# A change to a kernel

A Trainium2 kernel in raw Bass. Each change is traced through the code before it is run; then its result is given, and at the end why.

## The inputs

From the reference program:

~~~python
D_MODEL = 1024
BATCH = 1
SEQ = 512
DEPTH = 2
CHUNK = 64
Q_BLOCK = 128
HEAD_DIM = 64
N_HEADS_DIFF = 4
DIFF_V_DIM = 2 * HEAD_DIM
N_HEADS_SB = 8
N_HEADS_FOX = 8
W_DIFF = N_HEADS_DIFF * DIFF_V_DIM
W_SB = N_HEADS_SB * HEAD_DIM
W_FOX = N_HEADS_FOX * HEAD_DIM
D_MIX = W_DIFF + W_SB + W_FOX
ROT_DIM = HEAD_DIM // 4
ROPE_THETA = 500000.0
NORM_EPS = 1e-6
IN_SPLITS = [W_DIFF, W_DIFF, W_DIFF, W_DIFF,
             W_SB, W_SB, W_SB, W_SB,
             W_FOX, W_FOX, W_FOX, W_FOX,
             N_HEADS_FOX]
D_IN = sum(IN_SPLITS)
DEPTH_2 = 1
D_RNN = 1024
N_LRU_BLOCKS = 16
LRU_BLOCK = D_RNN // N_LRU_BLOCKS
CONV_WIDTH = 4
LRU_C = 8.0
ATTN_GROUPS = ((128, 1), (512, 4), (2048, 16))
N_GROUPS = len(ATTN_GROUPS)
HEADS_PER_GROUP = 4
HEAD_DIM_2 = 128
ATTN_WIDTH = N_GROUPS * HEADS_PER_GROUP * HEAD_DIM_2
ATTN_OUT_WIDTH = HEADS_PER_GROUP * HEAD_DIM_2
ROPE_DIM = HEAD_DIM_2 // 4
N_BRANCHES = 2
D_FF = ((8 * D_MODEL // 3 + 255) // 256) * 256
EPS = 1e-6
def setup_inputs(seed=0):
    out = dict(first_inputs(seed))
    for name, value in second_inputs(seed + 1).items():
        if name != "x":
            out[name + "_2"] = value
    return out
def setup_inputs(seed=0):
    import zlib
    import numpy as np
    out = dict(_drawn_inputs(seed))
    spreads = {}
    factors = {'diff_subln': 2.907,
     'pre_mix_norm_2': 3.445,
     'b_rg_2': 38.574,
     'b_ig_2': 27.355,
     'post_mix_norm_2': 5.13,
     'pre_ffn_norm_2': 12.353,
     'post_ffn_norm_2': 55.121,
     'conv_b_2': 4.478}
    for name, (base, spread) in spreads.items():
        noise = np.random.default_rng([zlib.crc32(name.encode()), seed]).standard_normal(out[name].shape)
        drawn = base * np.exp(spread * noise) if base else spread * noise
        out[name] = __import__('jax').numpy.asarray(drawn.astype(out[name].dtype))
    for name, factor in factors.items():
        out[name] = (out[name] * factor).astype(out[name].dtype)
    return out
~~~

## The kernel

This version passes the check below. Parts that the changes do not touch are left out, as marked.

~~~python
import math
import numpy as np
import concourse.bass as bass
from concourse import mybir
S, D, P = 512, 1024, 128
TT, DC = S // P, D // P
DEPTH, HD = 2, 64
KINDS = ("diff", "sb", "fox")
ROT1, ROT2 = 16, 32
H2, G2 = 4, 3
D_FF = 2816
FC = D_FF // P
NEG = -1e30
EPS = 1e-6
BC = 2
COLS = 512
RING = 4
LAM_INIT = [0.8 - 0.6 * math.exp(-0.3 * l) for l in range(DEPTH)]
HEADS_AT = {"diff": (10, 13, 16, 18), "sb": (11, 13, 16, 18), "fox": (12, 14, 16, 18), "dil": (8, 13, 17, 18)}
ATT_STEPS = 19
NORM_CHUNKS = (range(DC // 2), range(DC // 2, DC))
LRU_EARLY = 7
S0, S1, BT, BO = 4, 5, 6, 7
MASKS = ("causal", "strict", "chunk", "prev", "mod4d", "mod4", "mod16d", "mod16")
def plan():
    groups, steps, blocks = [], [], []
    def dense(tag, rows, orient, **more):
        g = dict(tag=tag, n=rows // BC, orient=orient, index=len(groups), first=len(blocks), **more)
        groups.append(g)
        out = []
        for k in range(g["n"]):
            out.append(("block", len(blocks), len(groups) - 1, k, (0, 1, 2, 3)))
            blocks.append((len(groups) - 1, k))
        out.append(("drain", len(groups) - 1))
        return out
# ... lines 36 to 49 left out
    def tile_by_tile(dense_steps):
        *rest, one, two, drain = dense_steps
        return rest + [blk[:4] + ((j,),) for j in range(4) for blk in (one, two)] + [drain]
    def attention(l, kind):
        return [("att", l, kind, n, part) for n in range(ATT_STEPS) for part in range(2)]
    def project(tag, l, ki, m=0):
        turn = KINDS[ki] == "diff" and tag == "qk"
        out = dense(tag, DC, "tok" if turn or tag == "v" else "feat", l=l, kind=KINDS[ki], ki=ki, m=m)
        return out + ([("rope", len(groups) - 1)] if turn else [])
    def output(l, ki):
        return [st for m in range(2) for st in dense("o", 4, "tok", l=l, kind=KINDS[ki], ki=ki, m=m)]
# ... lines 61 to 67 left out
        for ki, kind in enumerate(KINDS):
# ... lines 69 to 130 left out
    def take(key, bank, signal=True):
        use[key] = (bank, used[bank], full[bank] + 1 if signal else None)
        used[bank] += 1
        full[bank] += 1 if signal else 0
    marks, count = {}, {}
    def mark(name, key):
        count[name] = count.get(name, 0) + 1
        marks[name, key] = count[name]
# ... lines 139 to 195 left out
def unit_maps(kind):
    return range(3 if kind == "dil" else 2)
def value_maps(kind):
    return {"diff": range(1), "dil": range(3)}.get(kind, range(2))
STEPS, GROUPS, BLOCKS, USE, MARKS = plan()
NB = len(BLOCKS)
def build(nc, x, wstream, w_ff, f_bias, lam_vec, subln, gains, post_gains, masks, ident_in, sel_in, rope1, positions,
          inv_freq, conv_w, conv_b, w_gates, b_gates, lru_lambda, x_spill, out):
    f32, f32r, bf16, i32 = mybir.dt.float32, mybir.dt.float32r, mybir.dt.bfloat16, mybir.dt.int32
    ALU, ACT, AX = mybir.AluOpType, mybir.ActivationFunctionType, mybir.AxisListType
    cursor = [(nc.sbuf_base + 63) // 64 * 64]
    def at(name, shape, dt, offset=None):
        size = int(np.prod(shape[1:])) * mybir.dt.size(dt)
        if offset is None:
            offset = cursor[0]
            cursor[0] += (size + 63) // 64 * 64
        return nc.alloc_sbuf_tensor_at(name, list(shape), dt, offset=offset)
    x_res = at("x_res", [P, TT, D], f32)
    vhl = at("vhl", [P, TT, 8, 2, HD], f32r, cursor[0] - TT * D * 4)
    mix = x_res[:, :, :].rearrange("p t (a s) -> p (t a) s", s=S)
    act_at = cursor[0]
# ... lines 217 to 236 left out
    gate = at("gate", [P, 4, S], f32)
    q_dup = at("q_dup", [P, 4, 2, S], f32r)
    q_low = at("q_low", [P, 4, 2, S], f32r)
    k_hl = at("k_hl", [P, 4, 2, S], f32r)
# ... lines 241 to 244 left out
    wff_hl = at("wff_hl", [P, 2, DC, 8], f32r)
    lv = at("lv", [P, DEPTH, 4, HD], f32)
    lru_am = at("lru_am", [P, DC, 2, S], f32, arena)
    lru_hl = at("lru_hl", [P, DC, 2, S], f32r, arena)
    PAD = 4
# ... lines 250 to 255 left out
    hid_hl = at("hid_hl", [P, FC, 2, S], f32r, arena)
    cursor[0] = max(cursor[0], arena + FC * 2 * S * 4)
    mask_b = at("mask_b", [P, len(MASKS) + 1, P], bf16)
    ident = at("ident", [P, P], f32)
    sel = at("sel", [P, 8], f32)
    y_sq = at("y_sq", [P, P], f32)
    ones = at("ones", [P, 1], f32)
    zero = at("zero", [P, 1], f32)
    eps = at("eps", [P, 1], f32)
    g_pre = at("g_pre", [P, 4, DC], f32)
    g_post = at("g_post", [P, D], f32)
    fb = at("fb", [8, DEPTH], f32)
    sub_g = at("sub_g", [P, DEPTH], f32)
    rope_1 = at("rope_1", [P, 2, TT, ROT1 // 2], f32)
    rope_2 = at("rope_2", [P, 2, TT, ROT2 // 2], f32)
    ang = at("ang", [P, TT, ROT2 // 2], f32)
    red = at("red", [P, 2, TT, ROT2 // 2], f32)
    turns = at("turns", [P, 2, TT, ROT2 // 2], f32)
    posi = at("posi", [P, TT], i32)
    posf = at("posf", [P, TT], f32)
    invf = at("invf", [P, ROT2 // 2], f32)
    cw = at("cw", [P, DC, 4], f32)
    cb = at("cb", [P, DC], f32)
    wg = probs[:, 0:4, :].rearrange("p a (b n) -> p (a b) n", n=P)
    bg = at("bg", [P, 2, DC], f32)
    lam8 = at("lam8", [P, 3, DC], f32)
    stat = at("stat", [P, 64], f32)
    sums = at("sums", [P, 2, 4], f32)
    nmax = at("nmax", [P, 2, 4], f32)
    rinv = at("rinv", [P, 4, 2], f32)
    lam = at("lam", [P, 8], f32)
    bank = [nc.alloc_psum_tensor(f"bank{i}", [P, S], f32) for i in range(8)]
    s_high_done = nc.alloc_semaphore("high_done")
    s_low_done = nc.alloc_semaphore("low_done")
    s_block_used = nc.alloc_semaphore("block_used")
    s_consts = nc.alloc_semaphore("consts")
    s_first = nc.alloc_semaphore("first")
    s_dve_step = nc.alloc_semaphore("dve_step")
    s_act_step = nc.alloc_semaphore("act_step")
    s_rows_max = nc.alloc_semaphore("rows_max")
    s_sticks = nc.alloc_semaphore("sticks")
    s_qk_high = nc.alloc_semaphore("qk_high")
    s_v_high = nc.alloc_semaphore("v_high")
    s_p_high = nc.alloc_semaphore("p_high")
    s_soft = nc.alloc_semaphore("soft")
    s_pv_done = nc.alloc_semaphore("pv_done")
    s_rms = nc.alloc_semaphore("rms")
    s_y_high = nc.alloc_semaphore("y_high")
    s_y_low = nc.alloc_semaphore("y_low")
    x_in = [nc.alloc_semaphore(f"x_in{t}") for t in range(TT)]
    s_x_new = nc.alloc_semaphore("x_new")
    s_h_scale = nc.alloc_semaphore("h_scale")
    s_h_rows = nc.alloc_semaphore("h_rows")
    s_norm_high = nc.alloc_semaphore("norm_high")
    s_gain_in = nc.alloc_semaphore("gain_in")
    s_roped = nc.alloc_semaphore("roped")
    s_ff_split = nc.alloc_semaphore("ff_split")
    s_ff_log = nc.alloc_semaphore("ff_log")
    s_ck_ready = nc.alloc_semaphore("ck_ready")
    s_lam_dots = nc.alloc_semaphore("lam_dots")
    s_lam_exp = nc.alloc_semaphore("lam_exp")
    s_spilled = nc.alloc_semaphore("spilled")
    s_wg_in = nc.alloc_semaphore("wg_in")
    s_conv_done = nc.alloc_semaphore("conv_done")
    s_ix_done = nc.alloc_semaphore("ix_done")
    s_exp_done = nc.alloc_semaphore("exp_done")
    s_am_done = nc.alloc_semaphore("am_done")
    s_mult_done = nc.alloc_semaphore("mult_done")
    s_lru_val = nc.alloc_semaphore("lru_val")
    s_lru_high = nc.alloc_semaphore("lru_high")
    s_lru_low = nc.alloc_semaphore("lru_low")
    s_lam_log = nc.alloc_semaphore("lam_log")
    s_lam8_ready = nc.alloc_semaphore("lam8_ready")
    s_ang_ready = nc.alloc_semaphore("ang_ready")
    s_sin_done = nc.alloc_semaphore("sin_done")
    s_mix_high = nc.alloc_semaphore("mix_high")
    s_mix_low = nc.alloc_semaphore("mix_low")
    s_hid_val = nc.alloc_semaphore("hid_val")
    s_hid_high = nc.alloc_semaphore("hid_high")
    s_hid_low = nc.alloc_semaphore("hid_low")
    s_x_back = nc.alloc_semaphore("x_back")
    s_stored = nc.alloc_semaphore("stored")
    s_y_scale = nc.alloc_semaphore("y_scale")
    s_setup = nc.alloc_semaphore("setup")
    loaded = [nc.alloc_semaphore(f"loaded{i}") for i in range(RING)]
    bank_full = [nc.alloc_semaphore(f"bank_full{i}") for i in range(8)]
    bank_free = [nc.alloc_semaphore(f"bank_free{i}") for i in range(8)]
    def full(key):
        return bank_full[USE[key][0]], USE[key][2]
    def drained(key):
        return bank_free[USE[key][0]], USE[key][1] + 1
    def earlier(key):
        return bank_free[USE[key][0]], USE[key][1]
    def tile_full(g, j):
        if j < 3:
            return full(("dense", g, j))
        return s_block_used, GROUPS[g]["first"] + GROUPS[g]["n"]
    def bank_of(key):
        return bank[USE[key][0]]
    def freed(key):
        return bank_free[USE[key][0]]
    def filled(key):
        return bank_full[USE[key][0]]
    def group(tag, **m):
        return next(g for g in GROUPS if g["tag"] == tag and all(g.get(k) == v for k, v in m.items()))
    def group_drained(g):
        return [drained(("dense", g["index"], j)) for j in range(4)]
    def group_turned(g):
        return [drained(("rope", g["index"], j)) for j in range(4)]
    def geometry(kind, a, i):
        first = max(i - 1, 0) if kind == "dil" and a == 0 else 0
        return first, i + 1 - first
    def mask_of(kind, a, i, kb):
        if kind == "dil":
            if a == 0:
                return "causal" if kb == i else "prev"
            return ("mod4", "mod16")[a - 1] + ("d" if kb == i else "")
        return {"diff": "chunk", "sb": "strict", "fox": "causal"}[kind] if kb == i else None
    def p_slot(kind, n, a):
        return (n % 2) * (3 if kind == "dil" else 2) + a
    def operand(g):
        if g["tag"] == "o" or (g["tag"] == "mix" and g["which"] == 1):
            return y_hl
        if g["tag"] == "mix":
            return lru_hl
        return hid_hl if g["tag"] == "down" else act_hl
    LAST = [group("o", l=l, ki=len(KINDS) - 1, m=1)["index"] for l in range(DEPTH)]
    LAST += [group("o2", m=1)["index"], group("down", m=1)["index"]]
    AFTER_NORM = {("qk", 0, 0, 0): 0, ("qk", 1, 0, 0): 1, ("xr", 0, 0, 0): 2, ("ffn", 0, 0, 0): 3}
    def values_before(gi):
        n = 0
        for st in STEPS:
            if st == ("drain", gi):
                return n
            if st[0] == "att" and 0 <= st[3] - 2 < 16 and st[4] == 0:
                n += len(value_maps(st[2]))
    def prev_kind(l, kind):
        order = [(i, k) for i in range(DEPTH) for k in KINDS]
        return order[order.index((l, kind)) - 1]
    def norm_blocks(i):
        n = 0
        for st in STEPS:
            if st[:2] == ("norm", i):
                return n
            n += st[0] == "block" and st[4][-1] == 3
    def o_end(l, kind):
        order = [(i, k) for i in range(DEPTH) for k in KINDS] + [(2, "dil")]
        pl, pk = order[order.index((l, kind)) - 1]
        g = group("o", l=pl, kind=pk, m=1)
        return g["first"] + g["n"]
    def ready(pe, l, kind, m=0):
        if kind == "dil":
            for g in range(G2):
                for done_tile in group_turned(group("q2", g=g)):
                    pe.wait_ge(*done_tile)
                for done_tile in group_turned(group("k2", g=g)):
                    pe.wait_ge(*done_tile)
            return
        for done_tile in (group_turned if kind == "diff" else group_drained)(group("qk", l=l, kind=kind, m=m)):
            pe.wait_ge(*done_tile)
        if kind == "fox":
            pe.wait_ge(s_ck_ready, l + 1)
    def values_ready(pe, l, kind):
        for v in ([group("v2", g=g) for g in range(G2)] if kind == "dil" else [group("v", l=l, kind=kind)]):
            for done_tile in group_drained(v):
                pe.wait_ge(*done_tile)
    FIRST = [(ident, ident_in), (g_pre, gains)]
    CONSTS = [(mask_b, masks), (sel, sel_in), (wff, w_ff),
              (fb, f_bias), (lv, lam_vec), (sub_g, subln), (rope_1, rope1), (posi, positions),
              (invf, inv_freq), (cw, conv_w), (cb, conv_b), (bg, b_gates), (lam8[:, 0], lru_lambda)]
    def whole(t):
        return t if isinstance(t, bass.AP) else t[tuple(slice(None) for _ in t.shape)]
    with nc.Block() as block:
        @block.sync
        def _(sp):
            for t in range(TT):
                sp.dma_start(x_res[:, t, :], x.rearrange("b (t p) d -> p (b t) d", p=P)[:, t, :]).then_inc(x_in[t], 16)
                if t == 0:
                    for dst, src in FIRST:
                        sp.dma_start(whole(dst), whole(src)).then_inc(s_first, 16)
            for b in range(RING):
                if b == 2:
                    for dst, src in CONSTS:
                        sp.dma_start(whole(dst), whole(src)).then_inc(s_consts, 16)
                sp.dma_start(w_raw[:, b, :], wstream[b]).then_inc(loaded[b], 16)
            with sp.Fori(1, NB // RING) as turn:
                for slot in range(RING):
                    sp.wait_ge(s_block_used, turn * RING + slot - RING + 1)
                    sp.dma_start(w_raw[:, slot, :], wstream[bass.ds(turn * RING + slot, 1)].rearrange("a p n -> (a p) n"))\
                        .then_inc(loaded[slot], 16)
            for b in range(NB // RING * RING, NB):
                sp.wait_ge(s_block_used, b - RING + 1)
                sp.dma_start(w_raw[:, b % RING, :], wstream[b]).then_inc(loaded[b % RING], 16)
            for t in range(TT):
                sp.wait_ge(s_x_new, 3 * TT + t + 1)
                sp.dma_start(out.rearrange("b (t p) d -> p (b t) d", p=P)[:, t, :], x_res[:, t, :]).then_inc(s_stored, 16)
            sp.wait_ge(s_stored, 16 * TT)
        @block.gpsimd
        def _(pool):
            def low(b, slot):
                pool.wait_ge(s_high_done, b + 1)
                nc.gpsimd.tensor_tensor(
                    w_hl[:, slot, 1].rearrange("p c n -> p (c n)"), w_raw[:, slot, :],
                    w_hl[:, slot, 0].rearrange("p c n -> p (c n)").bitcast(f32),
                    ALU.subtract).then_inc(s_low_done, 1)
            with pool.Fori(0, NB // RING) as turn:
                for slot in range(RING):
                    low(turn * RING + slot, slot)
            for b in range(NB // RING * RING, NB):
                low(b, b % RING)
        @block.tensor
        def _(pe):
            def three(out_ap, hi, lo, feat, start, stop):
                (wh, wl), (ah, al) = hi, lo
                if feat:
                    pe.matmul(out_ap, wh, ah, start=start, stop=False)
                    pe.matmul(out_ap, wh, al, start=False, stop=False)
                    return pe.matmul(out_ap, wl, ah, start=False, stop=stop)
                pe.matmul(out_ap, ah, wh, start=start, stop=False)
                pe.matmul(out_ap, ah, wl, start=False, stop=False)
                return pe.matmul(out_ap, al, wh, start=False, stop=stop)
            def product(b, gi, k, tiles):
                g = GROUPS[gi]
                A, w = operand(g), w_hl[:, b % RING]
                if tiles[0] == 0:
                    last = (k + 1) * BC
                    if g["tag"] == "o":
                        pe.wait_ge(s_y_low, MARKS["y_low", (g["l"], g["kind"], last - 1)])
                    if g["tag"] == "mix":
                        if g["which"] == 0:
# ... lines 486 to 512 left out
            def norm_turn(i, part):
                for c in NORM_CHUNKS[part]:
                    if earlier(("norm", i, c))[1] > 0:
                        pe.wait_ge(*earlier(("norm", i, c)))
                for t in range(TT):
                    if part == 0:
                        pe.wait_ge(s_h_rows, i * TT + t + 1)
                    for c in NORM_CHUNKS[part]:
                        tr = pe.matmul(bank_of(("norm", i, c))[:, t * P:(t + 1) * P], x_res[:, t, c * P:(c + 1) * P],
                                       diag[:, t, :], start=True, stop=True)
                        if t == TT - 1:
                            tr.then_inc(filled(("norm", i, c)), 1)
            def forget(l):
                if earlier(("ff", l))[1] > 0:
                    pe.wait_ge(*earlier(("ff", l)))
                to = bank_of(("ff", l))
                pe.wait_ge(s_ff_split, l + 1)
                for c in range(DC):
                    mm = three(to[0:8, :], (wff_hl[:, 0, c], wff_hl[:, 1, c]), (act_hl[:, c, 0, :], act_hl[:, c, 1, :]),
                               True, start=(c == 0), stop=(c == DC - 1))
                mm.then_inc(filled(("ff", l)), 1)
            def rope_turn(gi, nth):
                pe.wait_ge(s_roped, nth)
                if nth == 1:
                    pe.wait_ge(s_first, 16 * len(FIRST))
                for j in range(4):
                    if earlier(("rope", gi, j))[1] > 0:
                        pe.wait_ge(*earlier(("rope", gi, j)))
                    to = bank_of(("rope", gi, j))
                    for t in range(TT):
                        tr = pe.transpose(to[:, t * P:(t + 1) * P], tok_tmp[:, t, j * P:(j + 1) * P], ident[:, :])
                    tr.then_inc(filled(("rope", gi, j)), 1)
# ... lines 545 to 567 left out
            def turn(l, kind, n, a):
                _, nb = geometry(kind, a, n % 4)
                if earlier(("T", l, kind, n, a))[1] > 0:
                    pe.wait_ge(*earlier(("T", l, kind, n, a)))
                to = bank_of(("T", l, kind, n, a))
                pe.wait_ge(*drained(("S", l, kind, n, 1 if kind == "diff" else a)))
                for kb in range(nb):
                    tr = pe.transpose(to[:, kb * P:(kb + 1) * P],
                                      probs[:, p_slot(kind, n, a), kb * P:(kb + 1) * P], ident[:, :])
                tr.then_inc(filled(("T", l, kind, n, a)), 1)
# ... lines 578 to 600 left out
            def heads_turn(l, kind, p):
                if earlier(("Y", l, kind, p))[1] > 0:
                    pe.wait_ge(*earlier(("Y", l, kind, p)))
                to = bank_of(("Y", l, kind, p))
                pe.wait_ge(*drained(("O", l, kind, 4 * p + 3)))
                for i in range(TT):
                    tr = pe.transpose(to[:, i * P:(i + 1) * P], y_tok[:, p, i, :], ident[:, :])
                tr.then_inc(filled(("Y", l, kind, p)), 1)
            def gates(c):
                if c == 0:
                    pe.wait_ge(s_wg_in, 16)
                pe.wait_ge(s_conv_done, c + 1)
                for w, name in enumerate("ri"):
                    if earlier((name, c))[1] > 0:
                        pe.wait_ge(*earlier((name, c)))
                    to = bank_of((name, c))
                    pe.matmul(to[:, :], wg[:, w * DC + c, :], xc[:, c, :], start=True, stop=True)\
                        .then_inc(filled((name, c)), 1)
            ropes = 0
            for st in STEPS:
# ... lines 621 to 626 left out
                elif st[0] == "ropeturn":
                    ropes += 1
                    rope_turn(st[1], ropes)
                    if ropes == 1:
                        pe.wait_ge(s_consts, 16 * len(CONSTS))
                elif st[:2] == ("lru", "decide"):
                    gates(st[2])
# ... lines 634 to 655 left out
        def _(act):
            step = [0]
            def link(ins):
                step[0] += 1
                ins.then_inc(s_act_step, 1)
                act.wait_ge(s_act_step, step[0])
            def high(b):
                if b >= NB:
                    return
                act.wait_ge(loaded[b % RING], 16 * (b // RING + 1))
                nc.scalar.activation(w_hl[:, b % RING, 0].rearrange("p c n -> p (c n)"), w_raw[:, b % RING, :],
                                     ACT.Copy).then_inc(s_high_done, 1)
            def row_scale(src, t, at_, first=None):
                lo = 0 if first is None else D // 2
                link(nc.scalar.activation(probs[:, 0:2, :].rearrange("p a s -> p (a s)")[:, lo:D], src[:, t, lo:D],
                                          ACT.Square, accum_out=stat[:, at_ + t:at_ + t + 1]))
                link(nc.scalar.activation(stat[:, at_ + 4 + t:at_ + 5 + t], stat[:, at_ + t:at_ + t + 1], ACT.Ln,
                                          bias=eps[:, 0:1] if first is None else first, scale=1.0 / D))
                return nc.scalar.activation(stat[:, at_ + 8 + t:at_ + 9 + t], stat[:, at_ + 4 + t:at_ + 5 + t],
                                            ACT.Exp, scale=-0.5)
            def norm_row(i, t):
                if i == 0:
                    act.wait_ge(x_in[t], 16)
                else:
                    act.wait_ge(s_x_new, (i - 1) * TT + t + 1)
                row_scale(x_res, t, 0).then_inc(s_h_scale, 1)
            def norm(i):
                if i == 0:
                    act.preload_act_table_set("natural_log_exp_and_others")
                    act.wait_ge(s_setup, 1)
                    for t in range(TT):
                        norm_row(0, t)
                    act.wait_ge(s_first, 16 * len(FIRST))
                act.dma_start(g_post[:, :], post_gains[i:i + 1, :].partition_broadcast(P)).then_inc(s_gain_in, 16)
                if i > 0:
                    act.wait_ge(s_block_used, norm_blocks(i))
            def norm_high(i, part):
                for c in NORM_CHUNKS[part]:
                    act.wait_ge(*full(("norm", i, c)))
                    nc.scalar.activation(act_hl[:, c, 0, :], bank_of(("norm", i, c))[:, :], ACT.Copy,
                                         scale=g_pre[:, i, c:c + 1]).then_inc(s_norm_high, 1)
            def forget(l):
                act.wait_ge(*drained(("ff", l)))
                link(nc.scalar.activation(ff_log, ff_in, ACT.Abs))
                link(nc.scalar.activation(ff_log, ff_log, ACT.Exp, scale=-1.0))
                nc.scalar.activation(ff_log, ff_log, ACT.Ln, bias=ones[0:8, 0:1]).then_inc(s_ff_log, 1)
                act.wait_ge(s_lam_dots, l + 1)
                nc.scalar.activation(lam[:, 2:4], lam[:, 0:2], ACT.Exp).then_inc(s_lam_exp, 1)
            def drain(gi):
# ... lines 705 to 712 left out
                if tag in ("qk", "q2", "k2") and g["orient"] == "tok":
                    before = [x["index"] for x in GROUPS[:gi] if x["orient"] == "tok" and x["tag"] in ("qk", "q2", "k2")]
                    if before:
                        act.wait_ge(*full(("rope", before[-1], 3)))
                if tag == "g" and (g["l"], g["ki"]) != (0, 0):
                    act.wait_ge(s_y_low, MARKS["y_low", prev_kind(g["l"], g["kind"]) + (3,)])
                for j in range(4):
                    act.wait_ge(*tile_full(gi, j))
                    ps = bank[j]
                    done = freed(("dense", gi, j))
                    if tag in ("qk", "q2", "k2") and g["orient"] == "tok":
                        nc.scalar.activation(tok_tmp[:, j, :], ps[:, :], ACT.Copy).then_inc(done, 1)
                    elif tag == "qk":
                        qk_high(g, j, ps)
                    elif tag == "v" and g["kind"] != "diff":
                        nc.scalar.activation(vhl[:, j, :, 1, :], ps[:, :].rearrange("p (h d) -> p h d", d=HD), ACT.Copy)\
                            .then_inc(s_v_high, 1)
                    elif tag == "v":
                        nc.scalar.activation(vv[:, j, :], ps[:, :], ACT.Copy).then_inc(done, 1)
                    elif tag == "v2":
                        nc.scalar.activation(v2[:, j, g["g"] * COLS:(g["g"] + 1) * COLS], ps[:, :], ACT.Copy).then_inc(done, 1)
                    elif tag == "g":
                        nc.scalar.activation(gate[:, j, :], ps[:, :], ACT.Silu).then_inc(done, 1)
                    elif tag == "xr":
                        nc.scalar.activation(xpad[:, 4 * g["m"] + j, PAD:], ps[:, :], ACT.Copy).then_inc(done, 1)
                    elif tag == "gr":
                        nc.scalar.activation(gelu[:, 4 * g["m"] + j, :], ps[:, :], ACT.Gelu_apprx_tanh).then_inc(done, 1)
                    elif tag == "gate" and g["which"] == 0:
                        if j == 0:
                            act.wait_ge(s_spilled, 32)
                        nc.scalar.activation(mix[:, 4 * g["m"] + j, :], ps[:, :], ACT.Sigmoid).then_inc(done, 1)
                    elif tag == "gate":
                        if j == 0:
                            act.wait_ge(s_pv_done, values_before(gi))
                        nc.scalar.activation(sig[:, 4 * g["m"] + j, :], ps[:, :], ACT.Sigmoid).then_inc(done, 1)
                    elif tag == "ffn" and j < 2:
                        n = 2 * g["m"] + j
                        if n - 1 > 0:
                            act.wait_ge(s_hid_val, n - 1)
                        nc.scalar.activation(probs[:, j, :], ps[:, :], ACT.Silu).then_inc(done, 1)
                    elif tag == "ffn":
                        n = 2 * g["m"] + j - 2
                        act.wait_ge(s_hid_val, n + 1)
                        nc.scalar.activation(hid_hl[:, n, 0, :], probs[:, j, :], ACT.Copy).then_inc(s_hid_high, 1)
                if tag == "g":
                    act.preload_act_table_set("sigmoid_and_others" if g["kind"] == "sb" else "natural_log_exp_and_others")
            def qk_high(g, j, ps):
                p, heads_ = 2 * g["m"] + j // 2, (slice(0, HD), slice(HD, P))
                if j % 2 == 0:
                    if (g["l"], g["ki"]) != (0, 0):
                        act.wait_ge(*full(("S",) + prev_kind(g["l"], g["kind"]) + (4 * p + 3, 1)))
                    for a in range(2):
                        for rows in heads_:
                            ins = nc.scalar.activation(q_dup[rows, p, a, :], ps[heads_[a], :], ACT.Copy, scale=HD ** -0.5)
                else:
                    for a in range(2):
                        ins = nc.scalar.activation(k_hl[heads_[a], p, a, :], ps[heads_[a], :], ACT.Copy)
                ins.then_inc(s_qk_high, 1)
            def rope(gi):
                g = GROUPS[gi]
                for j in range(4):
                    act.wait_ge(*full(("rope", gi, j)))
                    ps = bank_of(("rope", gi, j))
                    if g["tag"] == "qk":
                        qk_high(g, j, ps)
                        continue
                    scale = {"q2": (2 * HD) ** -0.5}.get(g["tag"], 1.0)
                    dst = {"q2": q2, "k2": k2}[g["tag"]]
                    nc.scalar.activation(dst[:, g["g"] * H2 + j, :], ps[:, :], ACT.Copy, scale=scale)\
                        .then_inc(freed(("rope", gi, j)), 1)
            def soften(l, kind, n):
                par = n % 2
                if n >= 2:
                    act.wait_ge(*full(("T", l, kind, n - 2, value_maps(kind)[-1])))
                for a in unit_maps(kind):
                    _, nb = geometry(kind, a, n % 4)
                    row = probs[:, p_slot(kind, n, a), 0:nb * P]
                    ps = bank_of(("S", l, kind, n, a))[:, 0:nb * P]
                    if kind == "sb":
                        act.wait_ge(*full(("S", l, kind, n, a)))
                        nc.scalar.activation(row, ps, ACT.Sigmoid)
                        nc.scalar.activation(ps, ps, ACT.Sigmoid, scale=-1.0).then_inc(s_sticks, 1)
                        continue
                    if kind != "dil" or a == 0:
                        act.wait_ge(s_rows_max, MARKS["rows_max", (l, kind, n, a)])
                    b = 0 if kind == "dil" else a
                    in_bank = kind == "diff" and a == 1
                    nc.scalar.activation(ps if in_bank else row, ps, ACT.Exp, bias=nmax[:, par, b:b + 1],
                                         accum_out=sums[:, par, a:a + 1])\
                        .then_inc(s_soft if in_bank else freed(("S", l, kind, n, a)), 1)
            def turned(l, kind, n, a):
                _, nb = geometry(kind, a, n % 4)
                m = USE["map", l, kind, n, a]
                act.wait_ge(*full(("T", l, kind, n, a)))
                if m > 2:
                    act.wait_ge(s_pv_done, m - 2)
                ps = bank_of(("T", l, kind, n, a))[:, 0:nb * P]
                if kind in ("sb", "fox"):
                    nc.scalar.activation(pt_hl[:, m % 3, 0, 0:nb * P], ps, ACT.Copy).then_inc(s_p_high, 1)
                    return
                nc.scalar.activation(probs_t[:, m % 3, 0:nb * P], ps, ACT.Copy).then_inc(freed(("T", l, kind, n, a)), 1)
            def row_rms(l, n):
                act.wait_ge(s_pv_done, USE["map", l, "diff", n, 0] + 1)
                link(nc.scalar.activation(y_sq[:, :], bank[BO][:, 0:P], ACT.Square, accum_out=stat[:, 16:17]))
                link(nc.scalar.activation(stat[:, 17:18], stat[:, 16:17], ACT.Ln, bias=eps[:, 0:1], scale=1.0 / P))
                nc.scalar.activation(stat[:, 18 + n % 2:19 + n % 2], stat[:, 17:18], ACT.Exp, scale=-0.5)\
                    .then_inc(s_rms, 1)
            def heads(l, kind, p):
                if kind == "dil":
                    act.wait_ge(*full(("Y", l, kind, p)))
                    ps = bank_of(("Y", l, kind, p))
                    src = ps[:, :]
                else:
                    act.wait_ge(*drained(("Y", l, kind, p)))
                    src = y_tmp[:, :]
                if p == 0 and (l, kind) != (0, KINDS[0]):
                    act.wait_ge(s_block_used, o_end(l, kind))
                nc.scalar.activation(y_hl[:, p, 0, :], src, ACT.Copy).then_inc(s_y_high, 1)
            def lru(part, c):
                if part == "decide":
                    if c == 0:
                        link(nc.scalar.activation(lam8[:, 1], lam8[:, 0], ACT.Abs))
                        link(nc.scalar.activation(lam8[:, 1], lam8[:, 1], ACT.Exp, scale=-1.0))
                        nc.scalar.activation(lam8[:, 1], lam8[:, 1], ACT.Ln, bias=ones[:, 0:1]).then_inc(s_lam_log, 1)
                    act.wait_ge(*full(("r", c)))
# ... lines 838 to 844 left out
                elif part == "decay":
                    act.wait_ge(*drained(("r", c)))
                    if c == 0:
                        act.wait_ge(s_lam8_ready, 1)
                    nc.scalar.activation(lru_am[:, c, 1, :], xpad[:, c, PAD:], ACT.Tanh, scale=lam8[:, 2, c:c + 1])
                    nc.scalar.activation(lru_am[:, c, 0, :], xpad[:, c, PAD:], ACT.Exp, scale=lam8[:, 2, c:c + 1])\
                        .then_inc(s_exp_done, 1)
                elif part == "scale":
                    act.wait_ge(s_am_done, c + 1)
                    nc.scalar.activation(lru_am[:, c, 1, :], lru_am[:, c, 1, :], ACT.Sqrt, scale=-1.0)\
                        .then_inc(s_mult_done, 1)
                else:
                    act.wait_ge(s_lru_val, c + 1)
                    nc.scalar.activation(lru_hl[:, c, 0, :], gelu[:, c, :], ACT.Copy).then_inc(s_lru_high, 1)
            def first_half(i):
                y = y_ffn if i == 3 else y_acc
                if i == 2:
                    act.wait_ge(s_mix_low, DC)
                    act.dma_start(x_res[:, :, :], x_spill).then_inc(s_x_back, 16)
                for t in range(TT):
                    act.wait_ge(*drained(("dense", LAST[i] - 1, t)))
                    link(nc.scalar.activation(probs[:, 0, :], y[:, t, 0:D // 2], ACT.Square,
                                              accum_out=stat[:, 40 + t:41 + t]))
                link(nc.scalar.activation(stat[:, 44:48], stat[:, 40:44], ACT.Identity, bias=eps[:, 0:1], scale=1.0 / D))
            def post(i):
                y = y_ffn if i == 3 else y_acc
                if i >= 2:
                    act.preload_act_table_set("natural_log_exp_and_others")
                for t in range(TT):
                    act.wait_ge(*drained(("dense", LAST[i], t)))
                    row_scale(y, t, 20, stat[:, 44 + t:45 + t]).then_inc(s_y_scale, 1)
                    if i < 3 and t > 0:
                        norm_row(i + 1, t - 1)
                if i < 3:
                    norm_row(i + 1, TT - 1)
            for st in STEPS:
# ... lines 881 to 931 left out
                elif st[0] == "mixsplit":
                    for c in range(4 * st[1], 4 * st[1] + 4):
                        act.wait_ge(*drained(("dense", group("mix", m=st[1], which=1)["index"], c % 4)))
                        nc.scalar.activation(act_hl[:, c, 0, :], mix[:, c, :], ACT.Copy).then_inc(s_mix_high, 1)
                elif st[0] == "post":
                    post(st[1])
        @block.vector
        def _(dve):
            step = [0]
            def link(ins):
                step[0] += 1
                ins.then_inc(s_dve_step, 1)
                dve.wait_ge(s_dve_step, step[0])
            def setup():
                link(nc.vector.memset(ones[:, :], 1.0))
                link(nc.vector.memset(zero[:, :], 0.0))
                link(nc.vector.memset(ck[:, :].bitcast(f32), 0.0))
                link(nc.vector.memset(eps[:, :], EPS))
                nc.vector.memset(sums[:, :, :], 0.0).then_inc(s_setup, 1)
                dve.wait_ge(s_setup, 1)
            def setup_constants():
                dve.wait_ge(s_consts, 16 * len(CONSTS))
                link(nc.vector.tensor_copy(sel_r[:, :], sel[:, :]))
                for l in range(DEPTH):
                    link(nc.vector.tensor_scalar(sub_g[:, l:l + 1], sub_g[:, l:l + 1], 1.0 - LAM_INIT[l], None, ALU.mult))
                for a, rows in enumerate((slice(HD, P), slice(0, HD))):
                    link(nc.vector.memset(q_low[rows, :, a, :].bitcast(f32), 0.0))
            def norm_row(i, t):
                dve.wait_ge(s_h_scale, i * TT + t + 1)
                nc.vector.tensor_scalar(diag[:, t, :], ident[:, :], stat[:, 8 + t:9 + t], None, ALU.mult)\
                    .then_inc(s_h_rows, 1)
            def norm(i):
                if i == 0:
                    dve.wait_ge(s_first, 16 * len(FIRST))
                    for t in range(TT):
                        norm_row(0, t)
            def norm_low(i, part):
                for c in NORM_CHUNKS[part]:
                    dve.wait_ge(s_norm_high, i * DC + c + 1)
                    nc.vector.scalar_tensor_tensor(
                        out=act_hl[:, c, 1, :], in0=bank[4 + c % 4][:, :], scalar=g_pre[:, i, c:c + 1],
                        in1=act_hl[:, c, 0, :].bitcast(f32), op0=ALU.mult, op1=ALU.subtract)\
                        .then_inc(freed(("norm", i, c)), 1)
            def forget_weights(l):
                link(nc.vector.tensor_copy(wff_hl[:, 0], wff[:, l]))
                nc.vector.tensor_tensor(wff_hl[:, 1], wff[:, l], wff_hl[:, 0].bitcast(f32), ALU.subtract)\
                    .then_inc(s_ff_split, 1)
                prod = y_tmp[:, 0:2 * HD].rearrange("p (a d) -> p a d", a=2)
                link(nc.vector.tensor_tensor(prod, lv[:, l, 0::2, :], lv[:, l, 1::2, :], ALU.mult))
                nc.vector.tensor_reduce(lam[:, 0:2], prod, AX.X, ALU.add).then_inc(s_lam_dots, 1)
# ... lines 982 to 998 left out
            def drain(gi, tiles=range(4)):
# ... lines 1000 to 1005 left out
                if tag == "v" and g["kind"] != "diff":
                    for j in range(4):
                        dve.wait_ge(s_v_high, MARKS["v_high", (gi, j)])
                        nc.vector.tensor_tensor(vhl[:, j, :, 0, :], bank[j][:, :].rearrange("p (h d) -> p h d", d=HD),
                                                vhl[:, j, :, 1, :].bitcast(f32), ALU.subtract)\
# ... lines 1011 to 1014 left out
                for j in tiles:
# ... lines 1016 to 1020 left out
                    if tag == "o":
# ... lines 1022 to 1024 left out
                        else:
                            dve.wait_ge(*drained(("dense", group("o", l=g["l"], ki=g["ki"] - 1, m=g["m"])["index"], j)))
                            nc.vector.tensor_tensor(dst, ps[:, :], dst, ALU.add).then_inc(done, 1)
                    elif tag == "o2":
# ... lines 1029 to 1052 left out
            def qk_low(g, j, key):
                p, heads_ = 2 * g["m"] + j // 2, (slice(0, HD), slice(HD, P))
                dve.wait_ge(s_qk_high, MARKS["qk_high", (g["index"], j)])
                ps = bank_of(key)
                for a, rows in enumerate(heads_):
# ... lines 1058 to 1061 left out
                    else:
                        ins = nc.vector.tensor_tensor(k_hl[heads_[1 - a], p, a, :], ps[rows, :],
                                                      k_hl[rows, p, a, :].bitcast(f32), ALU.subtract)
                ins.then_inc(freed(key), 1)
            def rope_low(gi):
                if GROUPS[gi]["tag"] == "qk":
                    for j in range(4):
                        qk_low(GROUPS[gi], j, ("rope", gi, j))
            def rope(gi, nth):
                g = GROUPS[gi]
                for t in range(TT):
                    dve.wait_ge(*drained(("dense", gi, t)))
                if g["tag"] in ("q2", "k2"):
                    dve.wait_ge(s_sin_done, 1)
                F, table = (2 * HD, rope_2) if g["tag"] in ("q2", "k2") else (HD, rope_1)
                nh, half = COLS // F, table.shape[3]
                rows = tok_tmp.rearrange("p t (h f) -> p t h f", f=F)
                r1, r2 = rows[:, :, :, 0:half], rows[:, :, :, half:2 * half]
                c = table[:, 0].unsqueeze(2).broadcast_to([P, TT, nh, half])
                s = table[:, 1].unsqueeze(2).broadcast_to([P, TT, nh, half])
                tmp = y_tok[:, 0:2, :, :].rearrange("p a t f -> p (a t f)").rearrange(
                    "p (k t h f) -> p k t h f", k=4, t=TT, h=nh)
                link(nc.vector.tensor_tensor(tmp[:, 0], r1, c, ALU.mult))
                link(nc.vector.tensor_tensor(tmp[:, 1], r2, s, ALU.mult))
                link(nc.vector.tensor_tensor(tmp[:, 2], r2, c, ALU.mult))
                link(nc.vector.tensor_tensor(tmp[:, 3], r1, s, ALU.mult))
                link(nc.vector.tensor_tensor(r1, tmp[:, 0], tmp[:, 1], ALU.subtract))
                nc.vector.tensor_tensor(r2, tmp[:, 2], tmp[:, 3], ALU.add).then_inc(s_roped, 1)
                dve.wait_ge(s_roped, nth)
            def stick(l, kind, n, a):
                _, nb = geometry(kind, a, n % 4)
                row = probs[:, p_slot(kind, n, a), 0:nb * P - 1]
                ps = bank_of(("S", l, kind, n, a))
                back = ps[:, 0:nb * P][:, ::-1]
                dve.wait_ge(s_sticks, MARKS["sticks", (l, kind, n, a)])
                link(nc.vector.tensor_tensor_scan(back, back, zero[:, 0:1].broadcast_to([P, nb * P]), 1.0, ALU.mult, ALU.add))
                nc.vector.tensor_tensor(row, ps[:, 1:nb * P], row, ALU.mult).then_inc(freed(("S", l, kind, n, a)), 1)
# ... lines 1099 to 1112 left out
            def inverses(l, kind, n):
                par = n % 2
                if kind == "diff":
                    dve.wait_ge(*drained(("S", l, kind, n, 0)))
                    dve.wait_ge(s_soft, MARKS["soft", (l, kind, n, 1)])
                else:
                    for a in unit_maps(kind):
# ... lines 1120 to 1132 left out
            def turned(l, kind, n, a):
# ... lines 1134 to 1137 left out
                if kind in ("sb", "fox"):
                    dve.wait_ge(s_p_high, MARKS["p_high", (l, kind, n, a)])
                    nc.vector.tensor_tensor(pt_hl[:, m % 3, 1, 0:nb * P], ps, pt_hl[:, m % 3, 0, 0:nb * P].bitcast(f32),
                                            ALU.subtract).then_inc(done, 1)
# ... lines 1142 to 1146 left out
            def outputs(l, kind, n):
# ... lines 1148 to 1152 left out
                if kind == "diff":
                    dve.wait_ge(s_rms, MARKS["rms", (l, kind, n)])
                    nc.vector.tensor_scalar(dst, o[:, 0:P], stat[:, 18 + n % 2:19 + n % 2], None, ALU.mult).then_inc(done, 1)
                    return
# ... lines 1157 to 1161 left out
                if kind == "sb":
                    nc.vector.tensor_reduce(heads_, passes, AX.X, ALU.add).then_inc(done, 1)
                    return
                both = o[:, 2 * P:3 * P].rearrange("p (a d) -> p a d", a=2)
# ... lines 1166 to 1168 left out
            def heads(l, kind, p):
                dve.wait_ge(*full(("Y", l, kind, p)))
                ps = bank_of(("Y", l, kind, p))
                if kind == "dil":
                    dve.wait_ge(s_y_high, MARKS["y_high", (l, kind, p)])
                    nc.vector.tensor_tensor(y_hl[:, p, 1, :], ps[:, :], y_hl[:, p, 0, :].bitcast(f32), ALU.subtract)\
                        .then_inc(freed(("Y", l, kind, p)), 1)
# ... lines 1176 to 1180 left out
                nc.vector.scalar_tensor_tensor(out=y_tmp[:, :], in0=ps[:, :], scalar=scalar, in1=gate[:, p, :],
                                               op0=ALU.mult, op1=ALU.mult).then_inc(freed(("Y", l, kind, p)), 1)
                dve.wait_ge(s_y_high, MARKS["y_high", (l, kind, p)])
                dve.wait_ge(*drained(("Y", l, kind, p)))
                nc.vector.tensor_tensor(y_hl[:, p, 1, :], y_tmp[:, :], y_hl[:, p, 0, :].bitcast(f32), ALU.subtract)\
                    .then_inc(s_y_low, 1)
                dve.wait_ge(s_y_low, MARKS["y_low", (l, kind, p)])
            def convolve(c):
                if c % 4 == 0:
                    for done_tile in group_drained(group("xr", m=c // 4)):
                        dve.wait_ge(*done_tile)
                dst = xc[:, c, :]
                link(nc.vector.tensor_scalar(dst, xpad[:, c, 1:1 + S], cw[:, c, 0:1], cb[:, c:c + 1], ALU.mult, ALU.add))
                for j in range(1, 3):
                    link(nc.vector.scalar_tensor_tensor(out=dst, in0=xpad[:, c, 1 + j:1 + j + S], scalar=cw[:, c, j:j + 1],
                                                        in1=dst, op0=ALU.mult, op1=ALU.add))
                nc.vector.scalar_tensor_tensor(out=dst, in0=xpad[:, c, 4:4 + S], scalar=cw[:, c, 3:4], in1=dst,
                                               op0=ALU.mult, op1=ALU.add).then_inc(s_conv_done, 1)
            def lru_low(c):
                dve.wait_ge(s_lru_high, c + 1)
                nc.vector.tensor_tensor(lru_hl[:, c, 1, :], gelu[:, c, :], lru_hl[:, c, 0, :].bitcast(f32), ALU.subtract)\
                    .then_inc(s_lru_low, 1)
# ... lines 1203 to 1237 left out
            def angles():
# ... lines 1239 to 1255 left out
                PI = 3.1415925
# ... lines 1257 to 1327 left out
def kernel(**inputs):
# ... lines 1329 to 1333 left out
    def by_chunk(v):
        v = v.reshape(v.shape[:-1] + (-1, P))
        return np.ascontiguousarray(np.moveaxis(v, -1, 0))
# ... lines 1337 to 1411 left out
    for name, v in given.items():
        given[name] = v = np.ascontiguousarray(v)
        args[name] = nc.dram_tensor(name, v.shape, mybir.dt.from_np(v.dtype), kind="ExternalInput").ap()
    args["x_spill"] = nc.dram_tensor("x_spill", (P, TT, D), mybir.dt.float32, kind="Internal").ap()
    args["out"] = nc.dram_tensor("out", (1, S, D), mybir.dt.float32, kind="ExternalOutput").ap()
# ... lines 1417 to 1419 left out
~~~

## The check

Each version is built for the chip and then run in the instruction-level simulator with its race detector on. The run must end, and the outputs must be finite and agree with the reference within bounds. A version can fail by a data race, a semaphore race, a deadlock, NaN or inf, wrong values, a read of memory that it has not written, or a refusal by the build. The simulator fills memory that was never written with NaN and refuses most reads of bytes that still belong to an earlier tile.

## Change 1, to the kernel above

~~~diff
--- before.py
+++ after.py
@@ -295,6 +295,7 @@
     s_rows_max = nc.alloc_semaphore("rows_max")
     s_sticks = nc.alloc_semaphore("sticks")
     s_qk_high = nc.alloc_semaphore("qk_high")
+    s_q_dup = nc.alloc_semaphore("q_dup_done")
     s_v_high = nc.alloc_semaphore("v_high")
     s_p_high = nc.alloc_semaphore("p_high")
     s_soft = nc.alloc_semaphore("soft")
@@ -413,6 +414,7 @@
             return
         for done_tile in (group_turned if kind == "diff" else group_drained)(group("qk", l=l, kind=kind, m=m)):
             pe.wait_ge(*done_tile)
+        pe.wait_ge(s_q_dup, 32 * (4 * (len(KINDS) * l + KINDS.index(kind)) + 2 * m + 2))
         if kind == "fox":
             pe.wait_ge(s_ck_ready, l + 1)
     def values_ready(pe, l, kind):
@@ -762,12 +764,15 @@
                     if (g["l"], g["ki"]) != (0, 0):
                         act.wait_ge(*full(("S",) + prev_kind(g["l"], g["kind"]) + (4 * p + 3, 1)))
                     for a in range(2):
-                        for rows in heads_:
-                            ins = nc.scalar.activation(q_dup[rows, p, a, :], ps[heads_[a], :], ACT.Copy, scale=HD ** -0.5)
+                        ins = nc.scalar.activation(q_dup[heads_[a], p, a, :], ps[heads_[a], :], ACT.Copy, scale=HD ** -0.5)
                 else:
                     for a in range(2):
                         ins = nc.scalar.activation(k_hl[heads_[a], p, a, :], ps[heads_[a], :], ACT.Copy)
                 ins.then_inc(s_qk_high, 1)
+                if j % 2 == 0:
+                    act.wait_ge(s_qk_high, MARKS["qk_high", (g["index"], j)])
+                    for a in range(2):
+                        act.dma_start(q_dup[heads_[1 - a], p, a, :], q_dup[heads_[a], p, a, :]).then_inc(s_q_dup, 16)
             def rope(gi):
                 g = GROUPS[gi]
                 for j in range(4):
~~~

### Trace

1. The diff, in order.
 - A semaphore `s_q_dup` is allocated.
 - `ready` gains a PE wait on it, value `32 * (4 * (3*l + ki) + 2*m + 2)`, for kinds other than "dil" (that branch returns earlier).
 - `qk_high`, even j: four ScalarE writes of `q_dup` become two, `q_dup[heads_[a], p, a, :]`.
 - `qk_high`, after `ins.then_inc(s_qk_high, 1)`: for even j, ACT waits on `s_qk_high`, then issues two `act.dma_start` copies from `q_dup[heads_[a], p, a, :]` to `q_dup[heads_[1 - a], p, a, :]`, +16 each on `s_q_dup`.

2. Coverage of `q_dup`. `heads_` is (0:64, 64:128). For a=0, ScalarE writes partitions 0:64 and the DMA fills 64:128. For a=1, ScalarE writes 64:128 and the DMA fills 0:64. Before the change all four (rows, a) pairs held `ps[heads_[a]] * HD ** -0.5`; the copies carry the same scaled values. The p indices are 2m + j//2: 0, 1 for m=0 and 2, 3 for m=1. The values are complete.

3. Does the DMA read its source after ScalarE has finished? `ins` is the a=1 activation, carrying the `s_qk_high` increment. ACT then waits for `MARKS["qk_high", (g["index"], j)]`. ScalarE is strict FIFO and the awaited increment is on the later activation. No stale source follows from the printed lines.

4. Totals. Each even j adds 2 × 16 = 32. One group has j=0 and j=2, so 64; one (l, kind) has two groups, so 128. l=0, diff, m=0: 32*2 = 64. l=0, sb, m=1: 32*(4+4) = 256 = 128+128. l=1, fox, m=1: 32*(20+4) = 768 = 6*128. The final value is reachable and matches, provided groups come in l, kind, m order, so no deadlock comes from the count.

5. Is each DMA operand legal for its issuer? The buffer is declared `q_dup = at("q_dup", [P, 4, 2, S], f32r)`, and no `bitcast(f32)` stands on either side of the new copy. Source and destination are both float32r. The Trainium skill's page on DMA bandwidth and descriptors says a float32r source is read as float32, so a float32r destination always counts as a cast, and that casting during DMA belongs to SWDGE, issued from GpSimd; the restriction is enforced at build time. `act.dma_start` is the ACT queue, which is HWDGE. This copy is therefore a float32-to-float32r cast on an engine that may not cast.

6. Could the passing code hold a counterexample? Its visible DMA destinations with printed types are `x_res`, `g_post`, `ident`, `g_pre`, `lv`, `sel`, `fb` in f32, `mask_b` in bf16 and `posi` in i32. High and low halves in f32r (`k_hl`, `vhl`, `act_hl`, `w_hl`, `wff_hl`) are written by compute engines where their writes are printed. The declarations of `w_raw` and `wff` are left out. No printed line sends a DMA into an f32r tensor, so the new copies are the first such ones visible, and nothing shown contradicts step 5.

7. Remaining place: sharing one semaphore among DMAs in flight. The m=0 wait is met at 64, while the m=1 group adds up to 128. ACT never waits on `s_q_dup`, so if the m=1 copies may be issued before the PE passes its m=0 wait, early engine completions of m=1 could make up the count of an unfinished m=0 copy. The Trainium skill's DMA page warns of precisely this and asks for one semaphore per slot in flight. Whether the PE's wait comes before its m=1 products depends on the order of the steps, set in lines that are left out. This is a possible semaphore race, reached only if the kernel builds.

8. Reuse of `q_dup` across kinds. Before the activations ACT waits for `full(("S",) + prev_kind(...) + (4 * p + 3, 1))`, the last scores of pair p, and the DMAs follow that wait in the queue, so overwriting earlier reads is held back. In `qk_low` the line that reads the query half is left out; the `q_low` memset zeroes only the opposite rows, which suggests that DVE needs the rows ScalarE still writes.

9. Weighing. The illegal cast occurs in every emitted even-j copy, on any schedule, and is met when the first `act.dma_start` is built or lowered. The shared-semaphore hazard is second, conditional on left-out order and only visible in simulation. The forecast is a refusal by the build at the ACT-issued DMA into the float32r `q_dup`.

Verdict before the run: the build refuses it (chance of passing: 6 in 100).

### Result

The version was refused by the build.

~~~text
ValueError: only gpsimd can initiate dmas that cast (dtypes that differ, or float32r to float32r), but attempted to cast in_=AP(tensor=SBTensorHandle(name='q_dup_63', shape=VecI64([128, 4, 2, 512]), dtype=dt.float32r, base_partition=0, manual_sbuf_range=(154752, 171136), manual_base_name='q_dup', donated_from=None), offset=0, ap=[[4096, 64], [1, 512]], const_val=None, runtime_checks=(), dep_tracking_offset=None) to out=AP(tensor=SBTensorHandle(name='q_dup_63', shape=VecI64([128, 4, 2, 512]), dtype=dt.float32r, base_partition=0, manual_sbuf_range=(154752, 171136), manual_base_name='q_dup', donated_from=None), offset=262144, ap=[[4096, 64], [1, 512]], const_val=None, runtime_checks=(), dep_tracking_offset=None)
  line 657, in build: @block.scalar
  line 904, in _: rope(st[1])
  line 782, in rope: qk_high(g, j, ps)
  line 775, in qk_high: act.dma_start(q_dup[heads_[1 - a], p, a, :], q_dup[heads_[a], p, a, :]).then_inc(s_q_dup, 16)
~~~

## Trying a fix

Step 5 found this fault: the refusal shows `q_dup`, float32r, on both sides of the copy that `act.dma_start` issues at line 775. Viewing both as `f32` moves the same bytes without a cast. Step 7's shared `s_q_dup` also needs each pair ordered behind earlier pairs.

~~~diff
--- before.py
+++ after.py
@@ -771,7 +771,11 @@
                 ins.then_inc(s_qk_high, 1)
                 if j % 2 == 0:
-                    act.wait_ge(s_qk_high, MARKS["qk_high", (g["index"], j)])
+                    nth = MARKS["qk_high", (g["index"], j)]
+                    act.wait_ge(s_qk_high, nth)
+                    if nth > 1:
+                        act.wait_ge(s_q_dup, 16 * (nth - 1))
                     for a in range(2):
-                        act.dma_start(q_dup[heads_[1 - a], p, a, :], q_dup[heads_[a], p, a, :]).then_inc(s_q_dup, 16)
+                        act.dma_start(q_dup[heads_[1 - a], p, a, :].bitcast(f32),
+                                      q_dup[heads_[a], p, a, :].bitcast(f32)).then_inc(s_q_dup, 16)
             def rope(gi):
                 g = GROUPS[gi]
~~~

Equal `f32` views make the copy a plain one, legal on the ACT queue. Even-j marks run 1, 3, 5, so `16 * (nth - 1)` counts 32 for every earlier pair, and later increments follow those that PE counted. ACT waits only for copies it has issued, so no deadlock follows. The risk left is a left-out reader of the copied halves, or groups outside l, kind, m order; a pass is likely. Chance of passing: 80 in 100.

The patched version passed the check.

The run confirms that `f32` views on both operands let the build accept the copies and that the check then passes; the patched version was not run on a chip. The patch cures the fault. Whether the new ACT wait was needed was not tested alone. Between j=0 and j=2 of one group it adds more order than needed, since one PE wait counts both, and gives up their overlap. The marks "1, 3, 5" rest on left-out lines.

## Why change 1 failed

The rule that decides is about the view of each operand: a float32r destination makes a DMA a cast, even from float32r, and a cast must be issued from GpSimd, by the message and the Trainium skill's DMA page. Before the change no DMA touched `q_dup` in the printed lines: four ScalarE activations wrote it, and a ScalarE activation may write float32r directly. The copied bytes had already been written by ScalarE through that view.

On a chip. The build refuses this version, so no program exists and nothing reaches a chip.

The trace in hindsight. Step 5 decided it. The counts 64, 256 and 768 in step 4 recount correctly. Step 6's list of DMA destinations with printed types is incomplete: `sub_g`, `rope_1`, `invf`, `cw`, `cb`, `bg` and `lam8` also stand in `CONSTS` and are declared f32, so its conclusion is unchanged. Step 9 is false where it says the fault is "met when the first `act.dma_start` is built or lowered": `norm` issues one earlier into `g_post`, which is f32 and legal, and the call that fails is the first copy in `qk_high`.

Step 7's order rests on left-out lines, and step 8's remark on which rows DVE needs is a guess; the refusal settles neither. The one-semaphore doubt of step 7 was never run without its cure. The patched version keeps one semaphore but makes ACT wait for the pairs already issued, so an increment that PE's wait did not count comes after those it counted, which is safe.

To carry over. When a copy done by a compute engine becomes a DMA from SP or ACT, check the dtype of the view on each side. Differing dtypes make it a cast, and so does a float32r destination, even from float32r. Float32 views on both sides, as in the patch, make it a plain copy; a copy that stays a cast must be issued from GpSimd.
